# Two-stage transformer with modulated attention layers, mixer, cross-attention and feed-forward blocks

A Trainium2 kernel in raw Bass, and a series of changes to it. Each change is traced through the code, then its result is given.

The kernel turns tokens into the feature-major residual `XT`, runs two modulated attention layers, turns a memory sequence into the context columns of `XT`, and then runs two rounds of feed-forward, mixer, cross-attention and feed-forward. The tensor engine writes its products to two pools of four PSUM banks: the scalar engine empties pool `A` and the vector engine empties pool `V`, and a full and a free semaphore per pool order each bank. Weights stream through a ring of five slots, and most other working buffers are overlapping views of the one tensor `BIG`, reused from phase to phase. Each norm passes squares from the scalar engine to the tensor engine for summing, takes the root on the scalar engine and the reciprocal on the vector engine. Ordering between engines is by explicit semaphores, and the vector engine waits on `dve_step`, or on another semaphore that its own instruction raises, between its own dependent instructions.

## The inputs

The reference program's inputs, by name, type and shape:

~~~text
x: float32 [1, 256, 1024]
c: float32 [1, 1024]
ctx: float32 [1, 256, 1024]
c_ctx: float32 [1024]
norm1_g: float32 [2, 1024]
norm2_g: float32 [2, 1024]
w_mod: float32 [2, 1024, 6144]
b_mod: float32 [2, 6144]
w_mlp1: float32 [2, 1024, 4096]
w_mlp2: float32 [2, 4096, 1024]
a_w_qkv: float32 [1, 1024, 3072]
a_q_norm_g: float32 [1, 64]
a_k_norm_g: float32 [1, 64]
a_lambda_q1: float32 [1, 64]
a_lambda_k1: float32 [1, 64]
a_lambda_q2: float32 [1, 64]
a_lambda_k2: float32 [1, 64]
a_subln_g: float32 [1, 128]
a_w_o: float32 [1, 1024, 1024]
b_w_qkv: float32 [1, 1024, 3072]
b_q_norm_g: float32 [1, 64]
b_k_norm_g: float32 [1, 64]
b_rpb: float32 [1, 16, 15, 31]
b_w_o: float32 [1, 1024, 1024]
c_w_in: float32 [0, 1024, 2048]
c_conv_w: float32 [0, 4, 1024]
c_conv_b: float32 [0, 1024]
c_fwd_w_a: float32 [0, 4, 256, 256]
c_fwd_b_a: float32 [0, 1024]
c_fwd_w_x: float32 [0, 4, 256, 256]
c_fwd_b_x: float32 [0, 1024]
c_fwd_lam: float32 [0, 1024]
c_bwd_w_a: float32 [0, 4, 256, 256]
c_bwd_b_a: float32 [0, 1024]
c_bwd_w_x: float32 [0, 4, 256, 256]
c_bwd_b_x: float32 [0, 1024]
c_bwd_lam: float32 [0, 1024]
c_w_o: float32 [0, 1024, 1024]
d_w_qkv: float32 [0, 1024, 1536]
d_q_norm_g: float32 [0, 64]
d_k_norm_g: float32 [0, 64]
d_w_o: float32 [0, 1024, 1024]
mem_2: float32 [1, 256, 1024]
positions_2: int32 [1, 256]
ffn1_norm_2: float32 [2, 1024]
ffn1_w_gu_2: float32 [2, 1024, 5632]
ffn1_w_down_2: float32 [2, 2816, 1024]
mix_norm_2: float32 [2, 1024]
w_in_2: float32 [2, 1024, 6734]
b_fgate_2: float32 [2, 6]
w_fox_out_2: float32 [2, 384, 1024]
w_dsa_out_2: float32 [2, 320, 1024]
w_sb_out_2: float32 [2, 320, 1024]
w_out_2: float32 [2, 1024, 1024]
ca_norm_2: float32 [2, 1024]
mem_norm_2: float32 [2, 1024]
ca_w_q_2: float32 [2, 1024, 512]
ca_w_kv_2: float32 [2, 1024, 1024]
ca_w_o_2: float32 [2, 512, 1024]
ffn2_norm_2: float32 [2, 1024]
ffn2_w_gu_2: float32 [2, 1024, 5632]
ffn2_w_down_2: float32 [2, 2816, 1024]
final_norm_2: float32 [1024]
~~~

## The kernel

This version passes the check below. Parts that the changes do not touch are left out, as marked.

~~~python
import math
from contextlib import ExitStack
import numpy as np
import concourse.bass as bass
from concourse import mybir
F32 = mybir.dt.float32
I32 = mybir.dt.int32
ALU = mybir.AluOpType
ACT = mybir.ActivationFunctionType
P = 128
D = 1024
KT = D // P
S = 256
CTX = slice(0, S)
LAT = slice(S, 2 * S)
ALL = slice(0, 2 * S)
DEPTH = 2
HEAD = 64
GRID_W = 64
FF1 = 4 * D
FF2 = 2816
N_MOD = 6
EPS = 1e-6
DA_HEADS = D // (2 * HEAD)
NA_HEADS = D // HEAD
NA_COLS, NA_ROWS_MAX = 16, 8
RPB_R, RPB_C = 2 * NA_ROWS_MAX - 1, 2 * NA_COLS - 1
N_FOX, N_DSA, N_SB, N_IDX = 6, 5, 5, 8
TOPK = min(256, S // 4)
FOX_W, DSA_W, SB_W = N_FOX * HEAD, N_DSA * HEAD, N_SB * HEAD
CA_HEADS, CA_W = 4, 512
O_FOX = 0
O_FG = 3 * FOX_W
O_DSA = O_FG + N_FOX
O_IQ = O_DSA + 3 * DSA_W
O_IK = O_IQ + N_IDX * HEAD
O_IW = O_IK + HEAD
O_SB = O_IW + N_IDX
O_GATE = O_SB + 3 * SB_W
SCALE = HEAD ** -0.5
CA_SCALE = float(np.float32(P ** -0.5))
LAM_INIT = 0.8 - 0.6 * math.exp(-0.3 * 0)
NEG = -3.0e38
TAKEN = -3.3e38
RING = 5
SLOT = 2048
BANKS = 4
ROWS = {}
# ... lines 49 to 56 left out
N_ROWS = _rows()
CONST = {}
# ... lines 59 to 107 left out
PACK = constant_pack()
class Pool:
    def __init__(self, banks, full, free):
        self.banks, self.full, self.free = banks, full, free
        self.n, self.emptied, self.where = 0, 0, {}
    def take(self, key):
        assert key not in self.where, key
        t = self.where[key] = self.n
        self.n += 1
        return self.banks[t % BANKS]
    def taken(self):
        return max(0, self.n - BANKS + 1)
    def nth(self, key):
        return self.where[key] + 1
    def bank(self, key):
        t = self.where[key]
        assert t == self.emptied, (key, t, self.emptied)
        self.emptied += 1
        return self.banks[t % BANKS]
class Seen:
    def __init__(self):
        self.count = {}
    def more(self, sem, n=1):
        self.count[sem.name] = self.count.get(sem.name, 0) + n
        return self.count[sem.name]
# ... lines 133 to 140 left out
def program(nc, I, out):
    ctx = ExitStack()
    with ctx:
        def sb(name, shape, dt=F32):
            return ctx.enter_context(nc.sbuf_tensor(name, shape, dt))
        sems = {}
        def sem(name):
            sems[name] = ctx.enter_context(nc.semaphore(name))
            return sems[name]
        XT = sb("XT", [P, KT, 2 * S])
        HT = sb("HT", [P, KT, 2 * S])
        BIG = sb("BIG", [P, 16384])
# ... lines 153 to 155 left out
        MOD = sb("MOD", [P, N_MOD * KT, 2])
        AM = sb("AM", [P, 2, KT, 2])
        cT = sb("cT", [P, KT, 2])
        gq = sb("gq", [P, 6])
        lamv = sb("lamv", [P, 4, HEAD])
        lamt = sb("lamt", [P, 8])
        lamj = sb("lamj", [P, HEAD])
        bfg = sb("bfg", [P, DEPTH, N_FOX])
        posi = sb("posi", [P, S], I32)
        cosB = sb("cosB", [P, S])
        sinB = sb("sinB", [P, S])
        RS = sb("RS", [P, 2 * S])
        RM = sb("RM", [P, S])
        Lb = sb("Lb", [P, 4, 512])
        Pb = sb("Pb", [P, 6, 512])
        PT = sb("PT", [P, 2, 512])
        TMP = sb("TMP", [P, 2, 512])
        SQ = sb("SQ", [P, 2, 512])
        RQ = sb("RQ", [P, 2, 512])
        T1 = sb("T1", [P, S])
        T2 = sb("T2", [P, S])
        mx = sb("mx", [P, 2, 4])
        nm = sb("nm", [P, 2, 2])
        rs = sb("rs", [P, 3, 2])
        rr = sb("rr", [P, 3, 2])
# ... lines 181 to 186 left out
        fga = sb("fga", [P, 2, N_FOX])
        cumh = HT[0:N_FOX, 0:N_FOX, CTX]
        cum = HT[0:N_FOX, N_FOX, CTX]
        def C(name):
            a, n = CONST[name]
            return con[:, a:a + n]
        def big(at, tiles, width):
            return BIG[:, at:at + tiles * width].rearrange("p (t n) -> p t n", n=width)
        xtok = big(0, 4, D)
        rowt = big(8192, 2, P)
        Qa, Ka, Va, Oa = big(0, 8, 512), big(4096, 8, 512), big(8192, 4, D), big(12288, 8, 512)
        Qn, On = big(0, 8, S), big(12288, 8, S)
        bias = [BIG[:, a:a + 2048].rearrange("p (t h k) -> p t h k", t=2, h=4) for a in (2048, 14336)]
        hid1 = big(0, 32, 512)
        hid2 = big(0, 22, S)
        FQ, FK, FV = big(0, 3, S), big(768, 3, S), big(1536, 2, FOX_W)
        DQ, DK, DV = big(2304, 3, S), big(3072, 3, S), big(3840, 2, DSA_W)
        IQ, IK = big(4480, 4, S), big(5504, 1, S)
        SQb, SK, SV = big(5760, 3, S), big(6528, 3, S), big(7296, 2, SB_W)
        FO, DO, SO = big(7936, 3, S), big(8704, 3, S), big(9472, 3, S)
        G = big(10240, 24, S)
        M = big(0, 8, S)
        CQ, CK, CV, CO = big(2304, 4, S), big(3328, 4, S), big(4352, 2, CA_W), big(5376, 4, S)
        HM = big(8192, 8, S)
        memtok = big(12288, 2, D)
        otok = big(0, 2, D)
        pa = [ctx.enter_context(nc.psum_tensor(f"pa{i}", [P, 512], F32)) for i in range(BANKS)]
        pv = [ctx.enter_context(nc.psum_tensor(f"pv{i}", [P, 512], F32)) for i in range(BANKS)]
        a_full, a_free = sem("a_full"), sem("a_free")
        v_full, v_free = sem("v_full"), sem("v_free")
        A, V = Pool(pa, a_full, a_free), Pool(pv, v_full, v_free)
        w_ready = [sem(f"w_ready{i}") for i in range(RING)]
# ... lines 219 to 255 left out
        def columns(w, c0, n):
            blocks.append([(P, 0, w.shape[0] // P, n, w[:, c0:c0 + n].rearrange("(t p) n -> p t n", p=P))])
        def by_columns(w, c0, c1, n=256):
            for c in range(c0, c1, n):
                columns(w, c, min(n, c1 - c))
# ... lines 261 to 309 left out
        def col(name, k, n=1):
            return cols[:, ROWS[name] + k:ROWS[name] + k + n]
        def pair_tiles(dq, dk):
            return [(dq, 0, 128), (dq, 1, 128), (dq, 2, 64), (dk, 0, 128), (dk, 1, 128), (dk, 2, 64)]
# ... lines 314 to 335 left out
        ROW_LOADS = len(row_loads)
        SMALL_LOADS = 6
        def spread(x, dims):
            return bass.AP(tensor=x.tensor, offset=0, ap=[[0, P]] + dims)
        block = ctx.enter_context(nc.Block())
        @block.tensor
        def _(pe):
            seen = Seen()
            state = {"block": 0, "pending": 0, "loads": [0] * RING}
            def mm(o, lhsT, rhs, start, stop, full=None):
                m = nc.tensor.matmul(o, lhsT=lhsT, rhs=rhs, start=start, stop=stop)
                note(m, full)
            def turn(o, x, full=None):
                note(nc.tensor.transpose(o, x, C("ident")), full)
            def note(m, full):
                if full is not None:
                    m.then_inc(full, 1)
                elif state["pending"]:
                    m.then_inc(w_used, 1)
                    state["pending"] -= 1
            def slot():
# ... lines 357 to 361 left out
                return ring[:, s, :]
            def slot_view(tiles, n):
                return slot()[:, 0:tiles * n].rearrange("p (t n) -> p t n", n=n)
            def used():
                state["pending"] += 1
            def group(pool, key, o, pairs):
                if pool.taken():
                    pe.wait_ge(pool.free, pool.taken())
                bank = pool.take(key)
                for i, (a, b, ready) in enumerate(pairs):
                    if ready is not None:
                        ready()
                    last = i == len(pairs) - 1
                    mm(o(bank), a, b, i == 0, last, pool.full if last else None)
            def linear(pool, key, n0, widths, tiles, rhs, N, ready=None, per_slot=256):
                w = slot_view(tiles, per_slot)
                c = 0
                for j, m in enumerate(widths):
                    group(pool, (key, n0 + j), lambda b, m=m: b[0:m, 0:N],
                          [(w[:, k, c:c + m], rhs(k), ready(k) if ready and j == 0 else None) for k in range(tiles)])
                    c += m
                used()
            def first_wait(sem_, per):
                return lambda k: (lambda: pe.wait_ge(sem_, seen.more(sem_, per)))
            def norm(key, tcols, src=None):
                N = tcols.stop - tcols.start
                group(A, key, lambda b: b[:, 0:N],
                      [(C("ones"), HT[:, k, tcols], lambda: pe.wait_ge(sq_ready, seen.more(sq_ready))) for k in range(KT)])
            def turn_in(key, tok, tiles):
                for k in range(KT):
                    if V.taken():
                        pe.wait_ge(v_free, V.taken())
                    b = V.take((key, k))
                    for t in range(tiles):
                        turn(b[:, t * P:(t + 1) * P], tok[:, t, k * P:(k + 1) * P], v_full if t == tiles - 1 else None)
            def modulation(i):
                if i == 0:
                    pe.wait_ge(c_ready, seen.more(c_ready, 2))
                if V.taken():
                    pe.wait_ge(v_free, V.taken())
                b = V.take(("mod", i))
                for n in range(N_MOD * KT):
                    if n % 2 == 0:
                        w = slot_view(KT, 256)
                    for k in range(KT):
                        done = n == N_MOD * KT - 1 and k == KT - 1
                        mm(b[:, 2 * n:2 * n + 2], w[:, k, n % 2 * P:(n % 2 + 1) * P], cT[:, k, :], k == 0, k == KT - 1,
                           v_full if done else None)
                    if n % 2:
                        used()
            def attention(tag, kind, todo, scores, values, dv, o_rows):
                for i in range(len(todo) + 3):
                    if i < len(todo):
                        for m in range(2 if kind == "diff" else 1):
                            pairs = scores(*todo[i], m)
                            if V.taken():
                                pe.wait_ge(v_free, V.taken())
                            b = V.take((tag, "S", i, m))
                            for j, (q, k, *where) in enumerate(pairs):
                                last = j == len(pairs) - 1
                                mm(b[:, where[0] if where else slice(0, todo[i][2])], q, k, j == 0, last,
                                   v_full if last else None)
                    if 0 <= i - 2 < len(todo):
                        u = i - 2
                        n = todo[u][2] // P
                        pe.wait_ge(pn_ready, seen.more(pn_ready))
                        if A.taken():
                            pe.wait_ge(a_free, A.taken())
                        b = A.take((tag, "T", u))
                        src = Pb[:, u % 3 * 2, :]
                        for t in range(n):
                            turn(b[:, t * P:(t + 1) * P], src[:, t * P:(t + 1) * P], a_full if t == n - 1 else None)
                    if i >= 3:
                        u = i - 3
                        h, qt, nk = todo[u]
                        pe.wait_ge(a_free, A.nth((tag, "T", u)))
                        r = o_rows(h)
                        group(V, (tag, "O", u), lambda b: b[r, 0:P],
                              [(values(h, t), PT[:, u % 2, t * P:(t + 1) * P], None) for t in range(nk // P)])
            def sub(h):
                return slice(h % 2 * HEAD, h % 2 * HEAD + HEAD)
            def plain_scores(q, k):
                return lambda h, t, n, m: [(q[sub(h), h // 2, t * P:(t + 1) * P], k[sub(h), h // 2, 0:n])]
# ... lines 445 to 518 left out
            def ffn(l, which):
                tag = ("f", l, which)
                norm((tag, "n"), LAT)
                for j in range(FF2 // P):
                    w = slot_view(KT, 256)
                    for s, pool in ((0, A), (1, V)):
                        group(pool, (tag, "gu"[s], j), lambda b: b[:, 0:S],
                              [(w[:, k, s * P:(s + 1) * P], HT[:, k, LAT],
                                (lambda: pe.wait_ge(h_ready, seen.more(h_ready))) if j == 0 and s == 0 else None) for k in range(KT)])
                    used()
                for n in range(KT):
                    if V.taken():
                        pe.wait_ge(v_free, V.taken())
                    b = V.take((tag, "dn", n))
                    for half in range(2):
                        w = slot_view(11, P)
                        for k in range(11):
                            kk = half * 11 + k
                            if n == 0:
                                pe.wait_ge(v_free, V.nth((tag, "u", kk)))
                            mm(b[:, 0:S], w[:, k, :], hid2[:, kk, :], kk == 0, kk == 21, v_full if kk == 21 else None)
                        used()
# ... lines 541 to 679 left out
            for j in range(2):
# ... lines 681 to 684 left out
                m = nc.tensor.transpose(b[:, 0:n], rowt[0:n, j, :], C("ident")[0:n, 0:n])
                m.then_inc(v_full, 1)
            pe.wait_ge(tok_in, 32)
            turn_in("x", xtok, 4)
# ... lines 689 to 708 left out
        @block.scalar
        def _(act):
            seen = Seen()
            steps = [0]
            def step(ins):
                steps[0] += 1
                ins.then_inc(act_step, 1)
                act.wait_ge(act_step, steps[0])
            qn_base = [0]
            def norm(key, tcols, sources, root, shift=None):
                N = tcols.stop - tcols.start
                for k in range(KT):
                    for s in sources(k):
                        act.wait_ge(v_free, V.nth(s))
                    nc.scalar.activation(HT[:, k, tcols], XT[:, k, tcols], ACT.Square).then_inc(sq_ready, 1)
                act.wait_ge(a_full, A.nth(key))
                b = A.bank(key)
                nc.scalar.activation(root[:, 0:N], b[:, 0:N], ACT.Sqrt, bias=C("eps"), scale=1.0 / D).then_inc(a_free, 1)
                if shift is not None:
                    for k in range(KT):
                        for half, w in halves(tcols):
                            act.wait_ge(hm_ready, seen.more(hm_ready))
                            nc.scalar.activation(HT[:, k, half], HT[:, k, half], ACT.Identity,
                                                 bias=MOD[:, shift * KT + k, w:w + 1]).then_inc(h_ready, 1)
            def halves(tcols):
                return [(LAT, 0)] if tcols == LAT else [(CTX, 1), (LAT, 0)]
            def copy(key, dst, src, scale=1.0, func=ACT.Copy):
                act.wait_ge(a_full, A.nth(key))
                b = A.bank(key)
                nc.scalar.activation(dst, src(b), func, scale=scale).then_inc(a_free, 1)
            def attention(tag, kind, todo, scale):
                maps = 2 if kind == "diff" else 1
                for i in range(len(todo) + 2):
                    if i < len(todo):
                        n = todo[i][2]
                        for m in range(maps):
                            act.wait_ge(nm_ready, seen.more(nm_ready))
                            nc.scalar.activation(Pb[:, i % 3 * 2 + m, 0:n], Lb[:, i % 2 * 2 + m, 0:n], ACT.Exp,
                                                 bias=nm[:, i % 2, m:m + 1], scale=scale,
                                                 accum_out=rs[:, i % 3, m:m + 1]).then_inc(p_ready, 1)
                    if i >= 2:
                        u = i - 2
                        n = todo[u][2]
                        copy((tag, "T", u), PT[:, u % 2, 0:n], lambda b: b[:, 0:n])
            def first_layer(i):
                norm(("n1", i), ALL, (lambda k: [("x", k)]) if i == 0 else (lambda k: [("dn", 0, k)]), RS, 0)
                tiles = qk_tiles(i)
                for j in range(len(tiles) + 1):
                    if j < len(tiles):
                        dst, c, _ = tiles[j]
                        n = c.stop - c.start
                        act.wait_ge(a_full, A.nth(("qk", i, j)))
                        b = A.bank(("qk", i, j))
                        nc.scalar.activation(dst[:, 0:n], b[:, 0:n], ACT.Copy)
                        nc.scalar.activation(SQ[:, j % 2, 0:n], b[:, 0:n], ACT.Square).then_inc(a_free, 1)
                    if j >= 1:
                        c = tiles[j - 1][1]
                        n = c.stop - c.start
                        act.wait_ge(a_full, A.nth(("qs", i, j - 1)))
                        b = A.bank(("qs", i, j - 1))
                        if j >= 3:
                            act.wait_ge(qn_ready, qn_base[0] + j - 2)
                        nc.scalar.activation(RQ[:, (j - 1) % 2, 0:n], b[:, 0:n], ACT.Sqrt, bias=C("eps"),
                                             scale=1.0 / HEAD).then_inc(a_free, 1)
                qn_base[0] += len(tiles)
                for n in range(4):
                    for t in range(4):
                        copy(("v", i, n, t), Va[:, t, n * 256:(n + 1) * 256], lambda b: b[:, 0:256])
                if i == 0:
                    todo = units("diff")
                    attention(("att", i), "diff", todo, 1.0)
                    for h in range(DA_HEADS + 1):
                        if h < DA_HEADS:
                            act.wait_ge(v_free, V.nth((("att", i), "O", 4 * h + 3)))
                            nc.scalar.activation(SQ[:, h % 2, :], Oa[:, h, :], ACT.Square).then_inc(o_sq, 1)
                        if h >= 1:
                            act.wait_ge(a_full, A.nth(("os", i, h - 1)))
                            b = A.bank(("os", i, h - 1))
                            if h >= 3:
                                act.wait_ge(o_ready, h - 2)
                            nc.scalar.activation(RQ[:, (h - 1) % 2, :], b[:, 0:512], ACT.Sqrt, bias=C("eps"),
                                                 scale=1.0 / P).then_inc(a_free, 1)
                    N, tc = 512, ALL
                else:
                    attention(("att", i), "near", units("near"), 1.0)
                    N, tc = S, LAT
                norm(("n2", i), tc, lambda k: [(("o", i), k)], RS, 3)
                for n in range(FF1 // P):
                    act.wait_ge(a_full, A.nth((("up", i), n)))
                    b = A.bank((("up", i), n))
                    if n >= 2:
                        act.wait_ge(hid_ready, i * (FF1 // P) + n - 1)
                    nc.scalar.activation(TMP[:, n % 2, 0:N], b[:, 0:N], ACT.Relu).then_inc(a_free, 1)
            def ffn(l, which, sources):
                tag = ("f", l, which)
                norm((tag, "n"), LAT, sources, RS)
                for j in range(FF2 // P):
                    act.wait_ge(a_full, A.nth((tag, "g", j)))
                    b = A.bank((tag, "g", j))
                    if j >= 2:
                        act.wait_ge(v_free, V.nth((tag, "u", j - 2)))
                    nc.scalar.activation(TMP[:, j % 2, 0:S], b[:, 0:S], ACT.Silu).then_inc(a_free, 1)
            def tokens_major(key, dst, n):
                for t in range(2):
                    copy((key, t), dst[:, t, :], lambda b: b[:, 0:n])
# ... lines 814 to 816 left out
            def mixer(l):
                norm(("mix", l), LAT, lambda k: [(("f", l, 1), "dn", k)], RS)
                for j in range(6):
                    copy((("fqk", l), j), (FQ if j < 3 else FK)[:, j % 3, :], lambda b: b[:, 0:S], SCALE if j < 3 else 1.0)
                tokens_major(("fv", l, 0), FV[:, :, 0:256], 256)
                tokens_major(("fv", l, 1), FV[:, :, 256:FOX_W], P)
                section(("dsa", l), DQ, DK)
                for n in range(2):
                    tokens_major(("dv", l, n), DV[:, :, n * 160:(n + 1) * 160], 160)
                for j in range(4):
                    copy((("iq", l, "qk"), j), IQ[:, j, :], lambda b: b[:, 0:S])
                copy(("ik", l), IK[:, 0, :], lambda b: b[:, 0:S])
                used = l * 2 * N_IDX
                for t in range(2):
                    for h in range(N_IDX):
                        n = P * (t + 1)
                        act.wait_ge(a_full, A.nth(("ix", l, t, h)))
                        b = A.bank(("ix", l, t, h))
                        i = t * N_IDX + h
                        if i >= 2:
                            act.wait_ge(ix_used, used + i - 1)
                        nc.scalar.activation(TMP[:, i % 2, 0:n], b[:, 0:n], ACT.Relu).then_inc(a_free, 1)
                section(("sb", l), SQb, SK)
                for n in range(2):
                    tokens_major(("sv", l, n), SV[:, :, n * 160:(n + 1) * 160], 160)
                act.wait_ge(v_free, V.nth((("fg", l), 1)))
                step(nc.scalar.activation(fg[:, :, :], fga[:, :, :], ACT.Abs))
                step(nc.scalar.activation(fg[:, :, :], fg[:, :, :], ACT.Exp, scale=-1.0))
                nc.scalar.activation(fg[:, :, :], fg[:, :, :], ACT.Ln, bias=C("ones")[:, 0:1]).then_inc(fe_ready, 1)
                for n in range(24):
                    copy((("g", l), n), G[:, n, :], lambda b: b[:, 0:S], 1.0, ACT.Sigmoid)
                attention(("fox", l), "fox", units("fox"), 1.0)
                attention(("dsa", l, "att"), "dsa", units("dsa"), 1.0)
                for i in range(N_SB + 1):
                    if i < N_SB:
                        h = i
                        act.wait_ge(v_free, V.nth(("z", l, h)))
                        e = Pb[:, h % 2, :]
                        step(nc.scalar.activation(e, Lb[:, h % 2, :], ACT.Abs))
                        step(nc.scalar.activation(e, e, ACT.Exp, scale=-1.0))
                        nc.scalar.activation(e, e, ACT.Ln, bias=C("ones")[:, 0:1]).then_inc(z_log, 1)
                    if i >= 1:
                        h = i - 1
                        act.wait_ge(v_free, V.nth(("za", l, h)))
                        nc.scalar.activation(TMP[:, h % 2, :], Pb[:, 2 + h % 2, :], ACT.Exp).then_inc(z_exp, 1)
# ... lines 862 to 872 left out
            nc.scalar.activation(sinB[:, :], sinB[:, :], ACT.Sin).then_inc(rope_ok, 1)
            nc.scalar.activation(cosB[:, :], cosB[:, :], ACT.Sin).then_inc(rope_ok, 1)
            act.wait_ge(v_free, V.nth(("rows", 1)))
            nc.scalar.activation(cT[:, :, 0], col("c", 0, KT), ACT.Silu).then_inc(c_ready, 1)
            nc.scalar.activation(cT[:, :, 1], col("cctx", 0, KT), ACT.Silu).then_inc(c_ready, 1)
            act.wait_ge(lam_p, seen.more(lam_p))
            nc.scalar.activation(lamt[:, 2:4], lamt[:, 0:2], ACT.Exp).then_inc(lam_e, 1)
            for i in range(DEPTH):
                first_layer(i)
            norm(("nm",), CTX, lambda k: [("m", k)], RM)
            for l in range(DEPTH):
                ffn(l, 1, (lambda k: [("dn", 1, k)]) if l == 0 else (lambda k: [(("f", l - 1, 2), "dn", k)]))
                mixer(l)
                cross(l)
                ffn(l, 2, lambda k: [(("co", l), k)])
            norm(("fin",), LAT, lambda k: [(("f", DEPTH - 1, 2), "dn", k)], RS)
            for t in range(2):
                for half in range(2):
                    copy(("out", t, half), otok[:, t, half * 512:(half + 1) * 512], lambda b: b[:, 0:512])
        @block.vector
        def _(dve):
# ... lines 894 to 896 left out
            def step(ins):
                steps[0] += 1
                ins.then_inc(dve_step, 1)
                dve.wait_ge(dve_step, steps[0])
            def halves(tcols):
                return [(LAT, 0)] if tcols == LAT else [(CTX, 1), (LAT, 0)]
            def copy_in(key, dst, src):
                dve.wait_ge(v_full, V.nth(key))
                b = V.bank(key)
                v.tensor_copy(dst, src(b)).then_inc(v_free, 1)
            def turn_in(key, tiles):
                for k in range(KT):
                    copy_in((key, k), XT[:, k, 0:tiles * P], lambda b: b[:, 0:tiles * P])
            def modulation(i):
                if i:
                    dve.wait_ge(v_free, V.nth(("dn", i - 1, KT - 1)))
                dve.wait_ge(v_full, V.nth(("mod", i)))
                b = V.bank(("mod", i))
                n = N_MOD * KT
                v.tensor_tensor(MOD[:, :, 0], b[:, 0:2 * n:2], col("bmod", i * n, n), ALU.add)
                v.tensor_tensor(MOD[:, :, 1], b[:, 1:2 * n:2], col("bmod", i * n, n), ALU.add).then_inc(v_free, 1)
                dve.wait_ge(v_free, V.nth(("mod", i)))
                for which, (name, at) in enumerate((("norm1", 1), ("norm2", 4))):
                    for w in range(2):
                        step(v.scalar_tensor_tensor(AM[:, which, :, w], MOD[:, at * KT:(at + 1) * KT, w], 1.0,
                                                    col(name, i * KT, KT), ALU.add, ALU.mult))
            def root(key, r, N):
                dve.wait_ge(a_free, A.nth(key))
                step(v.reciprocal(r[:, 0:N], r[:, 0:N]))
            def norm_mod(key, tcols, which):
                root(key, RS, tcols.stop - tcols.start)
                for k in range(KT):
                    for half, w in halves(tcols):
                        at = half.start - tcols.start
                        v.scalar_tensor_tensor(HT[:, k, half], XT[:, k, half], AM[:, which, k, w:w + 1],
                                               RS[:, at:at + S], ALU.mult, ALU.mult).then_inc(hm_ready, 1)
            def norm(key, name, k0):
                root(key, RS, S)
                for k in range(KT):
                    v.scalar_tensor_tensor(HT[:, k, LAT], XT[:, k, LAT], col(name, k0 + k), RS[:, 0:S],
                                           ALU.mult, ALU.mult).then_inc(h_ready, 1)
            def residual_gated(keys, gate, tcols):
                for k in range(KT):
                    dve.wait_ge(v_full, V.nth(keys(k)))
                    b = V.bank(keys(k))
                    for half, w in halves(tcols):
                        at = half.start - tcols.start
                        m = v.scalar_tensor_tensor(XT[:, k, half], b[:, at:at + S], MOD[:, gate * KT + k, w:w + 1],
                                                   XT[:, k, half], ALU.mult, ALU.add)
                    m.then_inc(v_free, 1)
            def residual(keys, factor):
                for k in range(KT):
                    dve.wait_ge(v_full, V.nth(keys(k)))
                    b = V.bank(keys(k))
                    v.scalar_tensor_tensor(XT[:, k, LAT], b[:, 0:S], factor, XT[:, k, LAT],
                                           ALU.mult, ALU.add).then_inc(v_free, 1)
            def attention(tag, kind, todo, masks, scale, o_dst):
                maps = 2 if kind == "diff" else 1
                for i in range(len(todo) + 3):
                    if i < len(todo):
                        parts = masks(*todo[i])
                        for m in range(maps):
                            key = (tag, "S", i, m)
                            dve.wait_ge(v_full, V.nth(key))
                            b = V.bank(key)
                            top = NEG
                            for j, (c0, c1, mask) in enumerate(parts):
                                best = mx[:, i % 2, 2 * m + j:2 * m + j + 1]
                                ins = v.tensor_tensor_reduce(Lb[:, i % 2 * 2 + m, c0:c1], b[:, c0:c1], mask, 1.0, top,
                                                             ALU.add, ALU.max, best)
                                if j < len(parts) - 1:
                                    step(ins)
                                top = best
                            ins.then_inc(v_free, 1)
                            dve.wait_ge(v_free, V.nth(key))
                            v.tensor_scalar(nm[:, i % 2, m:m + 1], best, -scale, None, ALU.mult).then_inc(nm_ready, 1)
                    if 0 <= i - 1 < len(todo):
                        u = i - 1
                        n = todo[u][2]
                        dve.wait_ge(p_ready, seen.more(p_ready, maps))
                        step(v.reciprocal(rr[:, u % 3, 0:maps], rs[:, u % 3, 0:maps]))
                        p0 = Pb[:, u % 3 * 2, 0:n]
                        if maps == 1:
                            v.tensor_scalar(p0, p0, rr[:, u % 3, 0:1], None, ALU.mult).then_inc(pn_ready, 1)
                        else:
                            step(v.tensor_tensor(rr[:, u % 3, 1:2], rr[:, u % 3, 1:2], lamt[:, 5:6], ALU.mult))
                            step(v.tensor_scalar(p0, p0, rr[:, u % 3, 0:1], None, ALU.mult))
                            v.scalar_tensor_tensor(p0, Pb[:, u % 3 * 2 + 1, 0:n], rr[:, u % 3, 1:2], p0,
                                                   ALU.mult, ALU.add).then_inc(pn_ready, 1)
                    if i >= 3:
                        h, t, _ = todo[i - 3]
                        r, dst = o_dst(h, t)
                        copy_in((tag, "O", i - 3), dst, lambda b: b[r, 0:P])
            def sub(h):
                return slice(h % 2 * HEAD, h % 2 * HEAD + HEAD)
            def two_heads(o):
                return lambda h, t: (sub(h), o[sub(h), h // 2, t * P:(t + 1) * P])
            def rotated(x, m, key, cos, sin):
                step(v.tensor_tensor(T1[0:m, :], x, cos[0:m, :], ALU.mult))
                dve.wait_ge(v_full, V.nth(key))
                b = V.bank(key)
                v.tensor_tensor(T2[0:m, :], b[0:m, 0:S], sin[0:m, :], ALU.mult).then_inc(v_free, 1)
                dve.wait_ge(v_free, V.nth(key))
                v.tensor_tensor(x, T1[0:m, :], T2[0:m, :], ALU.add).then_inc(q_ready, 1)
                dve.wait_ge(q_ready, seen.more(q_ready))
            def first_layer(i):
                modulation(i)
                norm_mod(("n1", i), ALL, 0)
                tiles = qk_tiles(i)
                for j in range(len(tiles) + 1):
                    if j < len(tiles):
                        x, c, which = tiles[j]
                        n = c.stop - c.start
                        r = RQ[:, j % 2, 0:n]
                        dve.wait_ge(a_free, A.nth(("qs", i, j)))
                        step(v.reciprocal(r, r))
                        g = gq[:, 2 * i + (which == "k"):2 * i + (which == "k") + 1]
                        v.scalar_tensor_tensor(x[:, 0:n], x[:, 0:n], g, r, ALU.mult, ALU.mult).then_inc(qn_ready, 1)
                        dve.wait_ge(qn_ready, seen.more(qn_ready))
                    if i == 0 and j >= 1:
                        rotated(tiles[j - 1][0][:, LAT], P, ("qr", i, j - 1), C("cos"), C("sin"))
                if i == 0:
                    attention(("att", i), "diff", units("diff"), lambda h, t, n: [(0, n, C("zero")[:, 0:n])], 1.0,
                              lambda h, t: (slice(0, P), Oa[:, h, t * P:(t + 1) * P]))
                    for h in range(DA_HEADS):
                        r = RQ[:, h % 2, :]
                        dve.wait_ge(a_free, A.nth(("os", i, h)))
                        step(v.reciprocal(r, r))
                        v.scalar_tensor_tensor(Oa[:, h, :], Oa[:, h, :], gq[:, 4:5], r, ALU.mult, ALU.mult)\
                         .then_inc(o_ready, 1)
                    N, tc = 512, ALL
                else:
                    attention(("att", i), "near", units("near"), lambda h, t, n: [(0, n, C("zero")[:, 0:n])], 1.0,
                              two_heads(On))
                    N, tc = S, LAT
                residual_gated(lambda k: (("o", i), k), 2, tc)
                norm_mod(("n2", i), tc, 1)
                for n in range(FF1 // P):
                    dve.wait_ge(a_free, A.nth((("up", i), n)))
                    t = TMP[:, n % 2, 0:N]
                    v.tensor_tensor(hid1[:, n, 0:N], t, t, ALU.mult).then_inc(hid_ready, 1)
                residual_gated(lambda k: ("dn", i, k), 5, tc)
            def ffn(l, which):
                tag = ("f", l, which)
                norm((tag, "n"), "ffn1" if which == 1 else "ffn2", l * KT)
                for j in range(FF2 // P):
                    dve.wait_ge(a_free, A.nth((tag, "g", j)))
                    dve.wait_ge(v_full, V.nth((tag, "u", j)))
                    b = V.bank((tag, "u", j))
                    v.tensor_tensor(hid2[:, j, :], b[:, 0:S], TMP[:, j % 2, 0:S], ALU.mult).then_inc(v_free, 1)
                residual(lambda k: (tag, "dn", k), 0.5)
# ... lines 1048 to 1058 left out
            def mixer(l):
                norm(("mix", l), "mix", l * KT)
                for t in range(2):
                    dve.wait_ge(v_full, V.nth((("fg", l), t)))
                    b = V.bank((("fg", l), t))
                    v.tensor_tensor(fga[:, t, :], b[:, 0:N_FOX], bfg[:, l, :], ALU.add).then_inc(v_free, 1)
                for t in range(2):
                    dve.wait_ge(v_full, V.nth((("iw", l), t)))
                    b = V.bank((("iw", l), t))
                    v.tensor_scalar(wix[:, t, :], b[:, 0:N_IDX], float(np.float32(N_IDX ** -0.5)),
# ... lines 1069 to 1105 left out
                for i in range(N_SB + 2):
                    if i < N_SB:
                        copy_in(("z", l, i), Lb[:, i % 2, :], lambda b: b[:, 0:512])
                    if 0 <= i - 1 < N_SB:
                        h = i - 1
                        dve.wait_ge(v_full, V.nth(("za", l, h)))
                        b = V.bank(("za", l, h))
                        lb = Pb[:, 2 + h % 2, :]
                        v.tensor_tensor(lb, b[:, 0:512], lb, ALU.add).then_inc(v_free, 1)
                        dve.wait_ge(z_exp, seen.more(z_exp))
                        v.tensor_tensor(PT[:, h % 2, :], TMP[:, h % 2, :], C("before"), ALU.mult).then_inc(z_att, 1)
# ... lines 1117 to 1126 left out
                for br in range(3):
                    for n in range(KT):
                        key = ("br", l, br, n)
                        dve.wait_ge(v_full, V.nth(key))
                        b = V.bank(key)
                        dst = M[:, n, :] if br == 0 else T1[:, :]
# ... lines 1133 to 1169 left out
            v.tensor_scalar(sinB[:, :], T2[:, :], lim, -lim, ALU.min, ALU.max).then_inc(ang_ok, 1)
            step(v.tensor_tensor_reduce(lamj[:, :], lamv[:, 0, :], lamv[:, 1, :], 1.0, 0.0, ALU.mult, ALU.add, lamt[:, 0:1]))
            v.tensor_tensor_reduce(lamj[:, :], lamv[:, 2, :], lamv[:, 3, :], 1.0, 0.0, ALU.mult, ALU.add,
                                   lamt[:, 1:2]).then_inc(lam_p, 1)
            for j in range(2):
                n = min(P, N_ROWS - j * P)
                copy_in(("rows", j), cols[:, j * P:j * P + n], lambda b: b[:, 0:n])
            dve.wait_ge(v_free, V.nth(("rows", 1)))
            for j, (name, f) in enumerate((("aq", SCALE), ("ak", 1.0), ("bq", SCALE), ("bk", 1.0), ("subln", 1.0 - LAM_INIT))):
                step(v.tensor_scalar(gq[:, j:j + 1], col(name, 0), f, None, ALU.mult))
            dve.wait_ge(lam_e, seen.more(lam_e))
            step(v.tensor_tensor(lamt[:, 4:5], lamt[:, 3:4], lamt[:, 2:3], ALU.subtract))
            step(v.tensor_scalar(lamt[:, 5:6], lamt[:, 4:5], -LAM_INIT, None, ALU.add))
            turn_in("x", 4)
            for i in range(DEPTH):
                first_layer(i)
            turn_in("m", 2)
            root(("nm",), RM, S)
            dve.wait_ge(rope_ok, seen.more(rope_ok, 2))
            for l in range(DEPTH):
                ffn(l, 1)
                mixer(l)
                cross(l)
                ffn(l, 2)
            norm(("fin",), "final", 0)
        @block.gpsimd
        def _(pool):
# ... lines 1197 to 1202 left out
            for c in range(4):
# ... lines 1204 to 1214 left out
                for t in range(2):
                    for h in range(4):
                        x = bias[c % 2][:, t, h, :]
                        nc.gpsimd.tensor_tensor(x, x, C("ncol"), ALU.add).then_inc(bias_ok, 1)
            pool.wait_ge(v_free, V.nth(("dn", 1, KT - 1)))
            pool.dma_start(memtok[:, :, :], I["mem_2"][0].rearrange("(t p) d -> p t d", p=P)).then_inc(mem_in, 16)
        @block.sync
        def _(sp):
            sp.dma_start(con[:, :], I["pack"]).then_inc(const_in, 16)
            for tile, p0, n, lo, hi, src in row_loads:
                sp.dma_start(rowt[p0:p0 + n, tile, lo:hi], src).then_inc(rows_in, 16)
            for at, name in ((0, "ctx"), (2, "x")):
                sp.dma_start(xtok[:, at:at + 2, :], I[name][0].rearrange("(t p) d -> p t d", p=P)).then_inc(tok_in, 16)
# ... lines 1228 to 1242 left out
_INS = ["x", "c", "ctx", "c_ctx", "norm1_g", "norm2_g", "w_mod", "b_mod", "w_mlp1", "w_mlp2", "a_w_qkv", "a_q_norm_g",
        "a_k_norm_g", "a_lambda_q1", "a_lambda_k1", "a_lambda_q2", "a_lambda_k2", "a_subln_g", "a_w_o", "b_w_qkv",
        "b_q_norm_g", "b_k_norm_g", "b_rpb", "b_w_o", "mem_2", "positions_2", "ffn1_norm_2", "ffn1_w_gu_2",
        "ffn1_w_down_2", "mix_norm_2", "w_in_2", "b_fgate_2", "w_fox_out_2", "w_dsa_out_2", "w_sb_out_2", "w_out_2",
        "ca_norm_2", "mem_norm_2", "ca_w_q_2", "ca_w_kv_2", "ca_w_o_2", "ffn2_norm_2", "ffn2_w_gu_2", "ffn2_w_down_2",
        "final_norm_2"]
def kernel(**inputs):
    import numpy as _np
    import concourse.bacc as _bacc
    from concourse import mybir as _mybir
    from concourse.bass_utils import run_bass_kernel_spmd as _run
    nc = _bacc.Bacc("TRN2", target_bir_lowering=False, num_devices=1)
    arrays, args = {}, {}
    for name in _INS + ["pack"]:
        a = PACK if name == "pack" else _np.ascontiguousarray(inputs[name])
        arrays[f"in_{name}_dram"] = a
        args[name] = nc.dram_tensor(f"in_{name}_dram", a.shape, _mybir.dt.from_np(a.dtype), kind="ExternalInput").ap()
    out = nc.dram_tensor("out_0_dram", (1, S, D), F32, kind="ExternalOutput").ap()
    program(nc, args, out)
    r = _run(nc, [arrays], core_ids=[0])
    return r.results[0]["out_0_dram"]
~~~

## The check

Each version is built for the chip and then run in the instruction-level simulator with its race detector on. The run must end, and the outputs must be finite and agree with the reference within bounds. A version can fail by a data race (a PSUM bank conflict among them), a semaphore race, a deadlock, NaN or inf, wrong values, a read of memory that it has not written, or a refusal by the build. The simulator fills memory that was never written with NaN and refuses most reads of bytes that still belong to an earlier tile.

## Change 1, to the kernel above

~~~diff
--- before.py
+++ after.py
@@ -165,6 +165,9 @@
         cosB = sb("cosB", [P, S])
         sinB = sb("sinB", [P, S])
         RS = sb("RS", [P, 2 * S])
+        XM = sb("XM", [P, 2 * S])
+        XQ = sb("XQ", [P, 2, 2 * S])
+        XQ2 = sb("XQ2", [P, 2 * S])
         RM = sb("RM", [P, S])
         Lb = sb("Lb", [P, 4, 512])
         Pb = sb("Pb", [P, 6, 512])
@@ -194,6 +197,7 @@
             return BIG[:, at:at + tiles * width].rearrange("p (t n) -> p t n", n=width)
         xtok = big(0, 4, D)
         rowt = big(8192, 2, P)
+        modrow = BIG[0:2, 8704:8704 + N_MOD * D]
         Qa, Ka, Va, Oa = big(0, 8, 512), big(4096, 8, 512), big(8192, 4, D), big(12288, 8, 512)
         Qn, On = big(0, 8, S), big(12288, 8, S)
         bias = [BIG[:, a:a + 2048].rearrange("p (t h k) -> p t h k", t=2, h=4) for a in (2048, 14336)]
@@ -397,18 +401,17 @@
             def modulation(i):
                 if i == 0:
                     pe.wait_ge(c_ready, seen.more(c_ready, 2))
+                for n in range(N_MOD * D // 256):
+                    w = slot_view(KT, 256)
+                    group(V, ("modr", i, n), lambda b: b[0:2, 0:256], [(cT[:, k, :], w[:, k, :], None) for k in range(KT)])
+                    used()
                 if V.taken():
                     pe.wait_ge(v_free, V.taken())
                 b = V.take(("mod", i))
+                pe.wait_ge(v_free, V.nth(("modr", i, N_MOD * D // 256 - 1)))
                 for n in range(N_MOD * KT):
-                    if n % 2 == 0:
-                        w = slot_view(KT, 256)
-                    for k in range(KT):
-                        done = n == N_MOD * KT - 1 and k == KT - 1
-                        mm(b[:, 2 * n:2 * n + 2], w[:, k, n % 2 * P:(n % 2 + 1) * P], cT[:, k, :], k == 0, k == KT - 1,
-                           v_full if done else None)
-                    if n % 2:
-                        used()
+                    m = nc.tensor.transpose(b[:, 2 * n:2 * n + 2], modrow[:, n * P:(n + 1) * P], C("ident")[0:2, 0:2])
+                    note(m, v_full if n == N_MOD * KT - 1 else None)
             def attention(tag, kind, todo, scores, values, dv, o_rows):
                 for i in range(len(todo) + 3):
                     if i < len(todo):
@@ -723,6 +726,7 @@
                     nc.scalar.activation(HT[:, k, tcols], XT[:, k, tcols], ACT.Square).then_inc(sq_ready, 1)
                 act.wait_ge(a_full, A.nth(key))
                 b = A.bank(key)
+                nc.scalar.activation(XM[:, 0:N], b[:, 0:N], ACT.Identity, bias=C("eps"), scale=1.0 / D)
                 nc.scalar.activation(root[:, 0:N], b[:, 0:N], ACT.Sqrt, bias=C("eps"), scale=1.0 / D).then_inc(a_free, 1)
                 if shift is not None:
                     for k in range(KT):
@@ -768,6 +772,7 @@
                         b = A.bank(("qs", i, j - 1))
                         if j >= 3:
                             act.wait_ge(qn_ready, qn_base[0] + j - 2)
+                        nc.scalar.activation(XQ[:, (j - 1) % 2, 0:n], b[:, 0:n], ACT.Identity, bias=C("eps"), scale=1.0 / HEAD)
                         nc.scalar.activation(RQ[:, (j - 1) % 2, 0:n], b[:, 0:n], ACT.Sqrt, bias=C("eps"),
                                              scale=1.0 / HEAD).then_inc(a_free, 1)
                 qn_base[0] += len(tiles)
@@ -786,6 +791,7 @@
                             b = A.bank(("os", i, h - 1))
                             if h >= 3:
                                 act.wait_ge(o_ready, h - 2)
+                            nc.scalar.activation(XQ[:, (h - 1) % 2, :], b[:, 0:512], ACT.Identity, bias=C("eps"), scale=1.0 / P)
                             nc.scalar.activation(RQ[:, (h - 1) % 2, :], b[:, 0:512], ACT.Sqrt, bias=C("eps"),
                                                  scale=1.0 / P).then_inc(a_free, 1)
                     N, tc = 512, ALL
@@ -910,6 +916,8 @@
             def modulation(i):
                 if i:
                     dve.wait_ge(v_free, V.nth(("dn", i - 1, KT - 1)))
+                for n in range(N_MOD * D // 256):
+                    copy_in(("modr", i, n), modrow[:, n * 256:(n + 1) * 256], lambda b: b[0:2, 0:256])
                 dve.wait_ge(v_full, V.nth(("mod", i)))
                 b = V.bank(("mod", i))
                 n = N_MOD * KT
@@ -920,9 +928,14 @@
                     for w in range(2):
                         step(v.scalar_tensor_tensor(AM[:, which, :, w], MOD[:, at * KT:(at + 1) * KT, w], 1.0,
                                                     col(name, i * KT, KT), ALU.add, ALU.mult))
+            def newton(r, x, t):
+                step(v.scalar_tensor_tensor(t, r, -0.5, r, ALU.mult, ALU.mult))
+                step(v.tensor_tensor(t, t, x, ALU.mult))
+                step(v.scalar_tensor_tensor(r, t, 1.5, r, ALU.add, ALU.mult))
             def root(key, r, N):
                 dve.wait_ge(a_free, A.nth(key))
                 step(v.reciprocal(r[:, 0:N], r[:, 0:N]))
+                newton(r[:, 0:N], XM[:, 0:N], XQ2[:, 0:N])
             def norm_mod(key, tcols, which):
                 root(key, RS, tcols.stop - tcols.start)
                 for k in range(KT):
@@ -1010,6 +1023,7 @@
                         r = RQ[:, j % 2, 0:n]
                         dve.wait_ge(a_free, A.nth(("qs", i, j)))
                         step(v.reciprocal(r, r))
+                        newton(r, XQ[:, j % 2, 0:n], XQ2[:, 0:n])
                         g = gq[:, 2 * i + (which == "k"):2 * i + (which == "k") + 1]
                         v.scalar_tensor_tensor(x[:, 0:n], x[:, 0:n], g, r, ALU.mult, ALU.mult).then_inc(qn_ready, 1)
                         dve.wait_ge(qn_ready, seen.more(qn_ready))
@@ -1022,6 +1036,7 @@
                         r = RQ[:, h % 2, :]
                         dve.wait_ge(a_free, A.nth(("os", i, h)))
                         step(v.reciprocal(r, r))
+                        newton(r, XQ[:, h % 2, :], XQ2[:, :])
                         v.scalar_tensor_tensor(Oa[:, h, :], Oa[:, h, :], gq[:, 4:5], r, ALU.mult, ALU.mult)\
                          .then_inc(o_ready, 1)
                     N, tc = 512, ALL
@@ -1251,7 +1266,7 @@
     import concourse.bacc as _bacc
     from concourse import mybir as _mybir
     from concourse.bass_utils import run_bass_kernel_spmd as _run
-    nc = _bacc.Bacc("TRN2", target_bir_lowering=False, num_devices=1)
+    nc = _bacc.Bacc("TRN2", target_bir_lowering=False, num_devices=1, dynamic_dma_scratch_size=4096)
     arrays, args = {}, {}
     for name in _INS + ["pack"]:
         a = PACK if name == "pack" else _np.ascontiguousarray(inputs[name])
~~~

The change computes the modulation as rows in `modrow` that are transposed back, and refines each reciprocal root with a `newton` step that reads saved means. Two things are to be checked: whether `modrow` shares no bytes of `BIG` with a buffer, such as `bias[1]`, in use at the same time, and whether `XM` keeps the mean of `("nm",)` until the vector engine's `root` has read it.

`modrow` covers columns 8704 to 8704 + 6144 - 1 = 14847 of `BIG`, and `bias[1]` starts at 14336. They share 512 columns on partitions 0 and 1, and the copies `n` = 22 and 23 of `("modr", i, n)` write them. Pool can fill `bias` only after layer 0's `hid1`, which spans all of `BIG`, is dead; the vector engine opens `modulation(1)` at that same event, `V.nth(("dn", 0, KT - 1))`. Each copy then waits only on `v_full`, behind products that wait on `v_free` and the weight ring. The Trainium skill's page "DMA: Bandwidth & Descriptors" says that a DMA's data has landed once the full increment of its completion semaphore has arrived, and no wait on that semaphore stands before these copies. Copy 22 therefore writes bytes that a bias load writes, unordered: a data race.

After `("nm",)` the scalar engine's `ffn(0, 1)` norm writes `XM` again, waiting on the vector engine only for `("dn", 1, k)`, which precede `root(("nm",), RM, S)`. That second fault lies later, because `modulation(1)` runs before `turn_in("m", 2)`.

Verdict: it fails with a data race.

Result: the version failed with a data race.

~~~text
RaceCondition: Single-core race (core 0)
WRITE(BIG) without proper synchronization with prior op WRITE(BIG) that updates bias_in to 272, but this WRITE only waited on bias_in >= 0. The prior op is SDMA packets on SWDGE queue 0 (qPoolDynamic) engines 0,1,2,3,4,5,6,7,8,9,10,11,12,13,14,15 (#22 on engine 0).
Prior Instruction I-15649 :  PL DMACopy out=[dt.float32@BIG_set+14336:[[16384, 64], [64, 4], [1, 64]]] in=[dt.float32@in_b_rpb_dram_set+2029:[[1, 64], [31, 4], [1, 64]]] queue=qPoolDynamic mode=Copy oob_is_err=True cce_op=AluOpType.bypass single_packet=False ant_dge_precooked=False  update:S[bias_in]+=16
Current Instruction I-12972 : DVE TensorCopy wait:S[v_full]>=186 out=[dt.float32@BIG_set+14336:[[16384, 2], [1, 256]]] in=[dt.float32@pv1_set:[[512, 2], [1, 256]]]  update:S[v_free]++1
~~~

## Change 2, to the kernel above

This one passes the check and is taken as given; some later changes start from it.

~~~diff
--- before.py
+++ after.py
@@ -920,6 +920,10 @@
                     for w in range(2):
                         step(v.scalar_tensor_tensor(AM[:, which, :, w], MOD[:, at * KT:(at + 1) * KT, w], 1.0,
                                                     col(name, i * KT, KT), ALU.add, ALU.mult))
+            def newton(r, x, t):
+                step(v.scalar_tensor_tensor(t, r, -0.5, r, ALU.mult, ALU.mult))
+                step(v.tensor_tensor(t, t, x, ALU.mult))
+                step(v.scalar_tensor_tensor(r, t, 1.5, r, ALU.add, ALU.mult))
             def root(key, r, N):
                 dve.wait_ge(a_free, A.nth(key))
                 step(v.reciprocal(r[:, 0:N], r[:, 0:N]))
~~~

## Change 3, on top of change 2

~~~diff
--- before.py
+++ after.py
@@ -165,6 +165,9 @@
         cosB = sb("cosB", [P, S])
         sinB = sb("sinB", [P, S])
         RS = sb("RS", [P, 2 * S])
+        XM = sb("XM", [P, 2 * S])
+        XQ = sb("XQ", [P, 2, 2 * S])
+        XQ2 = sb("XQ2", [P, 2 * S])
         RM = sb("RM", [P, S])
         Lb = sb("Lb", [P, 4, 512])
         Pb = sb("Pb", [P, 6, 512])
@@ -193,7 +196,8 @@
         def big(at, tiles, width):
             return BIG[:, at:at + tiles * width].rearrange("p (t n) -> p t n", n=width)
         xtok = big(0, 4, D)
-        rowt = big(8192, 2, P)
+        rowt = big(4096, 2, P)
+        modrow = BIG[0:2, 8192:8192 + N_MOD * D]
         Qa, Ka, Va, Oa = big(0, 8, 512), big(4096, 8, 512), big(8192, 4, D), big(12288, 8, 512)
         Qn, On = big(0, 8, S), big(12288, 8, S)
         bias = [BIG[:, a:a + 2048].rearrange("p (t h k) -> p t h k", t=2, h=4) for a in (2048, 14336)]
@@ -397,18 +401,17 @@
             def modulation(i):
                 if i == 0:
                     pe.wait_ge(c_ready, seen.more(c_ready, 2))
+                for n in range(N_MOD * D // 256):
+                    w = slot_view(KT, 256)
+                    group(V, ("modr", i, n), lambda b: b[0:2, 0:256], [(cT[:, k, :], w[:, k, :], None) for k in range(KT)])
+                    used()
                 if V.taken():
                     pe.wait_ge(v_free, V.taken())
                 b = V.take(("mod", i))
+                pe.wait_ge(v_free, V.nth(("modr", i, N_MOD * D // 256 - 1)))
                 for n in range(N_MOD * KT):
-                    if n % 2 == 0:
-                        w = slot_view(KT, 256)
-                    for k in range(KT):
-                        done = n == N_MOD * KT - 1 and k == KT - 1
-                        mm(b[:, 2 * n:2 * n + 2], w[:, k, n % 2 * P:(n % 2 + 1) * P], cT[:, k, :], k == 0, k == KT - 1,
-                           v_full if done else None)
-                    if n % 2:
-                        used()
+                    m = nc.tensor.transpose(b[:, 2 * n:2 * n + 2], modrow[:, n * P:(n + 1) * P], C("ident")[0:2, 0:2])
+                    note(m, v_full if n == N_MOD * KT - 1 else None)
             def attention(tag, kind, todo, scores, values, dv, o_rows):
                 for i in range(len(todo) + 3):
                     if i < len(todo):
@@ -723,6 +726,7 @@
                     nc.scalar.activation(HT[:, k, tcols], XT[:, k, tcols], ACT.Square).then_inc(sq_ready, 1)
                 act.wait_ge(a_full, A.nth(key))
                 b = A.bank(key)
+                nc.scalar.activation(XM[:, 0:N], b[:, 0:N], ACT.Identity, bias=C("eps"), scale=1.0 / D)
                 nc.scalar.activation(root[:, 0:N], b[:, 0:N], ACT.Sqrt, bias=C("eps"), scale=1.0 / D).then_inc(a_free, 1)
                 if shift is not None:
                     for k in range(KT):
@@ -768,6 +772,7 @@
                         b = A.bank(("qs", i, j - 1))
                         if j >= 3:
                             act.wait_ge(qn_ready, qn_base[0] + j - 2)
+                        nc.scalar.activation(XQ[:, (j - 1) % 2, 0:n], b[:, 0:n], ACT.Identity, bias=C("eps"), scale=1.0 / HEAD)
                         nc.scalar.activation(RQ[:, (j - 1) % 2, 0:n], b[:, 0:n], ACT.Sqrt, bias=C("eps"),
                                              scale=1.0 / HEAD).then_inc(a_free, 1)
                 qn_base[0] += len(tiles)
@@ -786,6 +791,7 @@
                             b = A.bank(("os", i, h - 1))
                             if h >= 3:
                                 act.wait_ge(o_ready, h - 2)
+                            nc.scalar.activation(XQ[:, (h - 1) % 2, :], b[:, 0:512], ACT.Identity, bias=C("eps"), scale=1.0 / P)
                             nc.scalar.activation(RQ[:, (h - 1) % 2, :], b[:, 0:512], ACT.Sqrt, bias=C("eps"),
                                                  scale=1.0 / P).then_inc(a_free, 1)
                     N, tc = 512, ALL
@@ -910,6 +916,8 @@
             def modulation(i):
                 if i:
                     dve.wait_ge(v_free, V.nth(("dn", i - 1, KT - 1)))
+                for n in range(N_MOD * D // 256):
+                    copy_in(("modr", i, n), modrow[:, n * 256:(n + 1) * 256], lambda b: b[0:2, 0:256])
                 dve.wait_ge(v_full, V.nth(("mod", i)))
                 b = V.bank(("mod", i))
                 n = N_MOD * KT
@@ -927,6 +935,7 @@
             def root(key, r, N):
                 dve.wait_ge(a_free, A.nth(key))
                 step(v.reciprocal(r[:, 0:N], r[:, 0:N]))
+                newton(r[:, 0:N], XM[:, 0:N], XQ2[:, 0:N])
             def norm_mod(key, tcols, which):
                 root(key, RS, tcols.stop - tcols.start)
                 for k in range(KT):
@@ -1014,6 +1023,7 @@
                         r = RQ[:, j % 2, 0:n]
                         dve.wait_ge(a_free, A.nth(("qs", i, j)))
                         step(v.reciprocal(r, r))
+                        newton(r, XQ[:, j % 2, 0:n], XQ2[:, 0:n])
                         g = gq[:, 2 * i + (which == "k"):2 * i + (which == "k") + 1]
                         v.scalar_tensor_tensor(x[:, 0:n], x[:, 0:n], g, r, ALU.mult, ALU.mult).then_inc(qn_ready, 1)
                         dve.wait_ge(qn_ready, seen.more(qn_ready))
@@ -1026,6 +1036,7 @@
                         r = RQ[:, h % 2, :]
                         dve.wait_ge(a_free, A.nth(("os", i, h)))
                         step(v.reciprocal(r, r))
+                        newton(r, XQ[:, h % 2, :], XQ2[:, :])
                         v.scalar_tensor_tensor(Oa[:, h, :], Oa[:, h, :], gq[:, 4:5], r, ALU.mult, ALU.mult)\
                          .then_inc(o_ready, 1)
                     N, tc = 512, ALL
@@ -1255,7 +1266,7 @@
     import concourse.bacc as _bacc
     from concourse import mybir as _mybir
     from concourse.bass_utils import run_bass_kernel_spmd as _run
-    nc = _bacc.Bacc("TRN2", target_bir_lowering=False, num_devices=1)
+    nc = _bacc.Bacc("TRN2", target_bir_lowering=False, num_devices=1, dynamic_dma_scratch_size=4096)
     arrays, args = {}, {}
     for name in _INS + ["pack"]:
         a = PACK if name == "pack" else _np.ascontiguousarray(inputs[name])
~~~

The change builds the modulation from rows in `modrow`, moves `rowt`, and calls `newton` after each reciprocal root with means saved in `XM` and `XQ`. Two things are to be checked: whether `modrow` and the moved `rowt` overlap nothing live in `BIG`, and whether the scalar engine's next `norm` writes `XM` only after `root(("nm",), RM, S)` has read it.

`modrow` covers columns 8192 to 14335 of `BIG`. `xtok` ends at 4095, `rowt` now covers 4096 to 4351, and `bias` covers 2048 to 4095 and 14336 to 16383, so none of them meets `modrow`. In layer 1 the vector engine first waits for `("dn", 0, KT - 1)`, after which `hid1` has been read. The first place holds.

For `("nm",)` the scalar engine waits for the copies `("m", k)`, writes `XM[:, 0:256]`, then `RM`, and increments `a_free`. The vector engine's `root(("nm",), RM, S)` then runs the reciprocal and `newton`, whose second instruction, `step(v.tensor_tensor(t, t, x, ALU.mult))`, reads `XM`.

The scalar engine's next norm, in `ffn(0, 1)`, waits for `("dn", 1, k)`, all freed before `turn_in("m", 2)`. Its `a_full` wait rests on tensor products that wait on `sq_ready` and `a_free`, both raised by the scalar engine itself. The newest vector instruction it knows to be finished is the copy `("m", 7)`. Its write of `XM[:, 0:256]` is thus unordered with the read in `newton`, which is a data race.

Verdict: it fails with a data race.

Result: the version failed with a data race.

~~~text
RaceCondition: Single-core race (core 0)
WRITE(XM) without proper synchronization with prior op READ(XM) which is DVE instruction #1081, but this WRITE is only synchronized with DVE instructions through #1078.
Prior Instruction I-13642 : DVE TensorTensor wait:S[dve_step]>=350 out=[dt.float32@XQ2_set:[[512, 128], [1, 256]]] in=[dt.float32@XQ2_set:[[512, 128], [1, 256]], dt.float32@XM_set:[[512, 128], [1, 256]]] op=AluOpType.mult  update:S[dve_step]++1
Current Instruction I-10566 : ACT Activation wait:S[a_full]>=238 out=[dt.float32@XM_set:[[512, 128], [1, 256]]] in=[dt.float32@pa1_set:[[512, 128], [1, 256]], dt.float32@con_set+5248:[[5250, 128], [1, 1]], 0.0009765625, 0] func=ActivationFunctionType.Identity 
~~~

## Change 4, on top of change 2

~~~diff
--- before.py
+++ after.py
@@ -165,6 +165,9 @@
         cosB = sb("cosB", [P, S])
         sinB = sb("sinB", [P, S])
         RS = sb("RS", [P, 2 * S])
+        XM = sb("XM", [P, 2 * S])
+        XQ = sb("XQ", [P, 2, 2 * S])
+        XQ2 = sb("XQ2", [P, 2 * S])
         RM = sb("RM", [P, S])
         Lb = sb("Lb", [P, 4, 512])
         Pb = sb("Pb", [P, 6, 512])
@@ -193,7 +196,8 @@
         def big(at, tiles, width):
             return BIG[:, at:at + tiles * width].rearrange("p (t n) -> p t n", n=width)
         xtok = big(0, 4, D)
-        rowt = big(8192, 2, P)
+        rowt = big(4096, 2, P)
+        modrow = BIG[0:2, 8192:8192 + N_MOD * D]
         Qa, Ka, Va, Oa = big(0, 8, 512), big(4096, 8, 512), big(8192, 4, D), big(12288, 8, 512)
         Qn, On = big(0, 8, S), big(12288, 8, S)
         bias = [BIG[:, a:a + 2048].rearrange("p (t h k) -> p t h k", t=2, h=4) for a in (2048, 14336)]
@@ -397,18 +401,17 @@
             def modulation(i):
                 if i == 0:
                     pe.wait_ge(c_ready, seen.more(c_ready, 2))
+                for n in range(N_MOD * D // 256):
+                    w = slot_view(KT, 256)
+                    group(V, ("modr", i, n), lambda b: b[0:2, 0:256], [(cT[:, k, :], w[:, k, :], None) for k in range(KT)])
+                    used()
                 if V.taken():
                     pe.wait_ge(v_free, V.taken())
                 b = V.take(("mod", i))
+                pe.wait_ge(v_free, V.nth(("modr", i, N_MOD * D // 256 - 1)))
                 for n in range(N_MOD * KT):
-                    if n % 2 == 0:
-                        w = slot_view(KT, 256)
-                    for k in range(KT):
-                        done = n == N_MOD * KT - 1 and k == KT - 1
-                        mm(b[:, 2 * n:2 * n + 2], w[:, k, n % 2 * P:(n % 2 + 1) * P], cT[:, k, :], k == 0, k == KT - 1,
-                           v_full if done else None)
-                    if n % 2:
-                        used()
+                    m = nc.tensor.transpose(b[:, 2 * n:2 * n + 2], modrow[:, n * P:(n + 1) * P], C("ident")[0:2, 0:2])
+                    note(m, v_full if n == N_MOD * KT - 1 else None)
             def attention(tag, kind, todo, scores, values, dv, o_rows):
                 for i in range(len(todo) + 3):
                     if i < len(todo):
@@ -715,7 +718,7 @@
                 ins.then_inc(act_step, 1)
                 act.wait_ge(act_step, steps[0])
             qn_base = [0]
-            def norm(key, tcols, sources, root, shift=None):
+            def norm(key, tcols, sources, root, shift=None, mean=XM):
                 N = tcols.stop - tcols.start
                 for k in range(KT):
                     for s in sources(k):
@@ -723,6 +726,7 @@
                     nc.scalar.activation(HT[:, k, tcols], XT[:, k, tcols], ACT.Square).then_inc(sq_ready, 1)
                 act.wait_ge(a_full, A.nth(key))
                 b = A.bank(key)
+                nc.scalar.activation(mean[:, 0:N], b[:, 0:N], ACT.Identity, bias=C("eps"), scale=1.0 / D)
                 nc.scalar.activation(root[:, 0:N], b[:, 0:N], ACT.Sqrt, bias=C("eps"), scale=1.0 / D).then_inc(a_free, 1)
                 if shift is not None:
                     for k in range(KT):
@@ -768,6 +772,7 @@
                         b = A.bank(("qs", i, j - 1))
                         if j >= 3:
                             act.wait_ge(qn_ready, qn_base[0] + j - 2)
+                        nc.scalar.activation(XQ[:, (j - 1) % 2, 0:n], b[:, 0:n], ACT.Identity, bias=C("eps"), scale=1.0 / HEAD)
                         nc.scalar.activation(RQ[:, (j - 1) % 2, 0:n], b[:, 0:n], ACT.Sqrt, bias=C("eps"),
                                              scale=1.0 / HEAD).then_inc(a_free, 1)
                 qn_base[0] += len(tiles)
@@ -786,6 +791,7 @@
                             b = A.bank(("os", i, h - 1))
                             if h >= 3:
                                 act.wait_ge(o_ready, h - 2)
+                            nc.scalar.activation(XQ[:, (h - 1) % 2, :], b[:, 0:512], ACT.Identity, bias=C("eps"), scale=1.0 / P)
                             nc.scalar.activation(RQ[:, (h - 1) % 2, :], b[:, 0:512], ACT.Sqrt, bias=C("eps"),
                                                  scale=1.0 / P).then_inc(a_free, 1)
                     N, tc = 512, ALL
@@ -879,7 +885,7 @@
             nc.scalar.activation(lamt[:, 2:4], lamt[:, 0:2], ACT.Exp).then_inc(lam_e, 1)
             for i in range(DEPTH):
                 first_layer(i)
-            norm(("nm",), CTX, lambda k: [("m", k)], RM)
+            norm(("nm",), CTX, lambda k: [("m", k)], RM, None, XQ[:, 0, :])
             for l in range(DEPTH):
                 ffn(l, 1, (lambda k: [("dn", 1, k)]) if l == 0 else (lambda k: [(("f", l - 1, 2), "dn", k)]))
                 mixer(l)
@@ -910,6 +916,8 @@
             def modulation(i):
                 if i:
                     dve.wait_ge(v_free, V.nth(("dn", i - 1, KT - 1)))
+                for n in range(N_MOD * D // 256):
+                    copy_in(("modr", i, n), modrow[:, n * 256:(n + 1) * 256], lambda b: b[0:2, 0:256])
                 dve.wait_ge(v_full, V.nth(("mod", i)))
                 b = V.bank(("mod", i))
                 n = N_MOD * KT
@@ -924,9 +932,10 @@
                 step(v.scalar_tensor_tensor(t, r, -0.5, r, ALU.mult, ALU.mult))
                 step(v.tensor_tensor(t, t, x, ALU.mult))
                 step(v.scalar_tensor_tensor(r, t, 1.5, r, ALU.add, ALU.mult))
-            def root(key, r, N):
+            def root(key, r, N, mean=XM):
                 dve.wait_ge(a_free, A.nth(key))
                 step(v.reciprocal(r[:, 0:N], r[:, 0:N]))
+                newton(r[:, 0:N], mean[:, 0:N], XQ2[:, 0:N])
             def norm_mod(key, tcols, which):
                 root(key, RS, tcols.stop - tcols.start)
                 for k in range(KT):
@@ -1188,7 +1197,7 @@
             for i in range(DEPTH):
                 first_layer(i)
             turn_in("m", 2)
-            root(("nm",), RM, S)
+            root(("nm",), RM, S, XQ[:, 0, :])
             dve.wait_ge(rope_ok, seen.more(rope_ok, 2))
             for l in range(DEPTH):
                 ffn(l, 1)
@@ -1255,7 +1264,7 @@
     import concourse.bacc as _bacc
     from concourse import mybir as _mybir
     from concourse.bass_utils import run_bass_kernel_spmd as _run
-    nc = _bacc.Bacc("TRN2", target_bir_lowering=False, num_devices=1)
+    nc = _bacc.Bacc("TRN2", target_bir_lowering=False, num_devices=1, dynamic_dma_scratch_size=4096)
     arrays, args = {}, {}
     for name in _INS + ["pack"]:
         a = PACK if name == "pack" else _np.ascontiguousarray(inputs[name])
~~~

The change builds the modulation from rows in `modrow`, moves `rowt`, and adds `newton` to `root`, with `XQ[:, 0, :]` holding the mean for `("nm",)`. Two things are to be checked: whether each mean in `XM` or `XQ[:, 0, :]` stays unwritten until `root` has read it, and whether `modrow` holds its rows, clear of live buffers in `BIG`, until the transposes have read them.

In the scalar engine's `norm`, the Identity that writes `mean` and the Sqrt that writes `root` have no wait between them. On the vector engine, `newton` reads `XM` before the normalising instructions read `RS`, so every wait that protects `RS` from the next norm also covers `XM`. For example, `("n2", i)` waits for `(("o", i), k)`, which the vector engine frees after `newton`. `("nm",)` is the norm whose successor has no such wait, and its mean goes to `XQ[:, 0, :]`. The other writers of `XQ` stand in `first_layer`, finished earlier in the scalar stream, so nothing overwrites it.

24 copies of 256 columns fill `modrow`, columns 8192 to 14335, clear of `xtok`, `rowt` at 4096 to 4351 and `bias[1]` from 14336. In layer 1, `hid1` is dead after `("dn", 0, KT - 1)`. The tensor engine waits for `("modr", i, 23)` before its 48 transposes. `Va` is written only after the scalar engine's `hm_ready` waits, which follow the vector engine's `v_full` wait for `("mod", i)`; the vector engine writes `Oa` and `On` after that wait too.

Verdict: it passes the check.

Result: the version passed the check.

## Change 5, on top of change 4

~~~diff
--- before.py
+++ after.py
@@ -1023,6 +1023,7 @@
                         r = RQ[:, j % 2, 0:n]
                         dve.wait_ge(a_free, A.nth(("qs", i, j)))
                         step(v.reciprocal(r, r))
+                        newton(r, XQ[:, j % 2, 0:n], XQ2[:, 0:n])
                         g = gq[:, 2 * i + (which == "k"):2 * i + (which == "k") + 1]
                         v.scalar_tensor_tensor(x[:, 0:n], x[:, 0:n], g, r, ALU.mult, ALU.mult).then_inc(qn_ready, 1)
                         dve.wait_ge(qn_ready, seen.more(qn_ready))
@@ -1035,6 +1036,7 @@
                         r = RQ[:, h % 2, :]
                         dve.wait_ge(a_free, A.nth(("os", i, h)))
                         step(v.reciprocal(r, r))
+                        newton(r, XQ[:, h % 2, :], XQ2[:, :])
                         v.scalar_tensor_tensor(Oa[:, h, :], Oa[:, h, :], gq[:, 4:5], r, ALU.mult, ALU.mult)\
                          .then_inc(o_ready, 1)
                     N, tc = 512, ALL
~~~

The change calls `newton` on the reciprocal roots of the query and key norms and of the first attention's output norm, with means from `XQ`. Two things are to be checked: whether the waits on `qn_ready` and `o_ready` keep each half of `XQ` unwritten until `newton` has read it, and whether the mean of `("nm",)` enters `XQ[:, 0, :]` only after the last such read.

For query or key tile `u`, the scalar engine writes `XQ[:, u % 2]`. From `u` = 2 it first waits for `qn_ready` at `qn_base[0]` + `u` - 1. The vector engine raises `qn_ready` once per tile, after `newton`, so tile `u` - 2, the last user of that half, has been read. For output head `u` from 2, the wait is `o_ready` at `u` - 1, raised after `newton` in the same way.

The first two writes of each loop have other guards. Layer 0's heads follow waits for freed `"O"` banks, which the vector engine frees after its last tile. Layer 1's tiles follow the norm's waits for `("dn", 0, k)`, freed after the head loop. The scratch `XQ2` belongs to the vector engine alone, and each `newton` instruction is stepped.

The scalar engine's `("nm",)` norm waits for all eight copies `("m", k)`. The vector engine issues these in `turn_in("m", 2)`, after both calls of `first_layer` and every tile's `newton`. No later line writes `XQ` before `root` reads `XQ[:, 0, :]`, so both places hold.

Verdict: it passes the check.

Result: the version passed the check.
